# A change to a kernel

A Trainium2 kernel in raw Bass for eight cores. Each change is traced through the code before it is run; then its result is given, and at the end why.

## The reference

~~~python
import jax, jax.numpy as jnp
from jax import lax
import numpy as np
D_MODEL = 1024
BATCH = 4
SEQ = 8192
DEPTH = 1
CHUNK = 64
MIX_WIDTH = D_MODEL
CONV_WIDTH = MIX_WIDTH // 2
CONV_GROUPS = 8
CONV_K = 3
GMLP_WIDTH = MIX_WIDTH - CONV_WIDTH
GMLP_HEADS = 8
GMLP_HEAD_DIM = GMLP_WIDTH // GMLP_HEADS
GMLP_BLOCK = 128
D_FF = 4 * D_MODEL
IN_PROJ = 3 * CONV_WIDTH + 2 * GMLP_WIDTH
EPS = 1e-6
kernel_name = "hybrid_conv_gmlp_parallel_block"
def rmsnorm(x, g):
    xf = x.astype(jnp.float32)
    y = xf * lax.rsqrt(jnp.mean(xf * xf, axis=-1, keepdims=True) + EPS)
    return (y * g.astype(jnp.float32)).astype(x.dtype)
def layernorm(x, g, b):
    xf = x.astype(jnp.float32)
    mu = jnp.mean(xf, axis=-1, keepdims=True)
    xc = xf - mu
    y = xc * lax.rsqrt(jnp.mean(xc * xc, axis=-1, keepdims=True) + EPS)
    return (y * g.astype(jnp.float32) + b.astype(jnp.float32)).astype(x.dtype)
def causal_depthwise_conv(z, w):
    s = z.shape[1]
    zp = jnp.pad(z, ((0, 0), (CONV_K - 1, 0), (0, 0)))
    y = zp[:, 0:s] * w[:, 0]
    for k in range(1, CONV_K):
        y = y + zp[:, k:k + s] * w[:, k]
    return y
def spatial_gating(v, w_s, b_s):
    bsz, s, _ = v.shape
    nb = s // GMLP_BLOCK
    idx = jnp.arange(GMLP_BLOCK)
    mask = (idx[None, :] // CHUNK) <= (idx[:, None] // CHUNK)
    w = jnp.where(mask[None], w_s, jnp.zeros_like(w_s))
    vb = v.reshape(bsz, nb, GMLP_BLOCK, GMLP_HEADS, GMLP_HEAD_DIM)
    out = jnp.einsum('hij,bnjhd->bnihd', w, vb)
    out = out + jnp.transpose(b_s)[None, None, :, :, None]
    return out.reshape(bsz, s, GMLP_WIDTH)
def setup_inputs(seed: int = 0) -> dict:
    key = jax.random.key(seed)
    ks = jax.random.split(key, 16)
    f32 = jnp.float32
    nrm = lambda k, shape, scale: (jax.random.normal(k, shape, f32) * scale)
    return {
        "x": jax.random.normal(ks[0], (BATCH, SEQ, D_MODEL), f32),
        "norm1_g": 1.0 + nrm(ks[1], (DEPTH, D_MODEL), 0.02),
        "w_in": nrm(ks[2], (DEPTH, D_MODEL, IN_PROJ), D_MODEL ** -0.5),
        "conv_w": nrm(ks[3], (DEPTH, CONV_WIDTH, CONV_K), CONV_K ** -0.5),
        "gmlp_ln_g": 1.0 + nrm(ks[4], (DEPTH, GMLP_WIDTH), 0.02),
        "gmlp_ln_b": nrm(ks[5], (DEPTH, GMLP_WIDTH), 0.02),
        "gmlp_ws": nrm(ks[6], (DEPTH, GMLP_HEADS, GMLP_BLOCK, GMLP_BLOCK), GMLP_BLOCK ** -0.5),
        "gmlp_bs": 1.0 + nrm(ks[7], (DEPTH, GMLP_HEADS, GMLP_BLOCK), 0.02),
        "out_norm_conv_g": 1.0 + nrm(ks[8], (DEPTH, CONV_WIDTH), 0.02),
        "out_norm_gmlp_g": 1.0 + nrm(ks[9], (DEPTH, GMLP_WIDTH), 0.02),
        "w_out": nrm(ks[10], (DEPTH, MIX_WIDTH, D_MODEL), MIX_WIDTH ** -0.5),
        "norm2_g": 1.0 + nrm(ks[11], (DEPTH, D_MODEL), 0.02),
        "w_up": nrm(ks[12], (DEPTH, D_MODEL, D_FF), D_MODEL ** -0.5),
        "w_down": nrm(ks[13], (DEPTH, D_FF, D_MODEL), D_FF ** -0.5),
        "final_g": 1.0 + nrm(ks[14], (D_MODEL,), 0.02),
    }
def reference(x, norm1_g, w_in, conv_w, gmlp_ln_g, gmlp_ln_b, gmlp_ws, gmlp_bs,
              out_norm_conv_g, out_norm_gmlp_g, w_out, norm2_g, w_up, w_down, final_g):
    c = CONV_WIDTH
    for l in range(DEPTH):
        h = rmsnorm(x, norm1_g[l])
        p = jnp.einsum('bsd,de->bse', h, w_in[l])
        b_gate = p[..., 0:c]
        c_gate = p[..., c:2 * c]
        xc = p[..., 2 * c:3 * c]
        u = p[..., 3 * c:3 * c + GMLP_WIDTH]
        v = p[..., 3 * c + GMLP_WIDTH:]
        y_a = b_gate * causal_depthwise_conv(c_gate * xc, conv_w[l])
        v = layernorm(v, gmlp_ln_g[l], gmlp_ln_b[l])
        y_b = u * spatial_gating(v, gmlp_ws[l], gmlp_bs[l])
        y = jnp.concatenate([rmsnorm(y_a, out_norm_conv_g[l]),
                             rmsnorm(y_b, out_norm_gmlp_g[l])], axis=-1)
        x = x + jnp.einsum('bse,ed->bsd', y, w_out[l])
        h2 = rmsnorm(x, norm2_g[l])
        a = jax.nn.relu(jnp.einsum('bsd,df->bsf', h2, w_up[l]))
        x = x + jnp.einsum('bsf,fd->bsd', a * a, w_down[l])
    return rmsnorm(x, final_g)
~~~

## The kernel

This version passes the check below. Parts that the changes do not touch are left out, as marked.

~~~python
import contextlib
import random
import numpy as np
import concourse.bass as bass
import concourse.mybir as mybir
from concourse.bass_utils import run_bass_kernel_spmd
F32 = mybir.dt.float32
BF16 = mybir.dt.bfloat16
F16 = mybir.dt.float16
ALU = mybir.AluOpType
AF = mybir.ActivationFunctionType
NCORES = 8
# ... lines 13 to 15 left out
TOK = SEQ * BATCH // NCORES
MT = 512
NMT = TOK // MT
NGRP = NMT // 2
# ... lines 20 to 22 left out
KB = 1024
ENGS = ("pe", "act", "dve", "pool", "sp")
DMA_FIRST, DMA_LAT = 2.3, {"sp": 2.0, "act": 2.0, "pool": 3.5}
class Op:
    __slots__ = ("eng", "fn", "dma_key", "deps", "needs_inc", "sem", "semval", "waits", "idx", "occ", "dur",
# ... lines 28 to 36 left out
    def keys(self):
        return [("ps", id(self))]
# ... lines 39 to 41 left out
    def rearrange(self, *a, **k):
        return Late(self.bank, lambda t: self.fn(t).rearrange(*a, **k))
    def ap(self):
        return self.fn(self.bank.phys)
# ... lines 46 to 48 left out
    def __init__(self, rate=310e3):
        self.rate, self.t, self.work = rate, DMA_FIRST, {"sp": [], "pool": [], "act": []}
# ... lines 51 to 72 left out
class Sched:
# ... lines 74 to 78 left out
    def add(self, eng, fn, reads=(), writes=(), occ=0.1, dur=None, dma_key=None, nbytes=0, key=None, banks=(), margin=0.0,
            packet=1.0, group=None):
        op = Op()
        op.margin, op.packet = margin, packet
        op.eng, op.fn, op.dma_key, op.idx, op.nbytes = eng, fn, dma_key, len(self.ops), nbytes
        op.occ = occ
        op.dur = occ + 0.09 if dur is None else dur
        op.key, op.fixed = op.idx if key is None else key, key is not None
        op.banks = banks
        op.opens = None
        for b in banks:
            if not b.ops:
                op.opens = b
            b.ops.append(op)
            b.left += 1
        op.deps, op.needs_inc, op.sem, op.semval, op.waits = [], False, None, None, []
        deps = {}
        for k in reads:
            for w in self.last_w.get(k, ()):
                deps[id(w)] = w
        for k in writes:
            joins = group is not None and self.groups.get(k, (None, None))[0] == group
            for w in self.groups[k][1] if joins else list(self.last_w.get(k, ())) + self.readers.get(k, []):
                deps[id(w)] = w
        for k in reads:
            self.readers.setdefault(k, []).append(op)
        for k in writes:
            if group is not None and self.groups.get(k, (None, None))[0] == group:
                self.last_w[k].append(op)
                continue
            self.groups[k] = (group, list(self.last_w.get(k, ())) + self.readers.get(k, []))
            self.last_w[k] = [op]
            self.readers[k] = []
        deps.pop(id(op), None)
        op.deps = list(deps.values())
        self.ops.append(op)
        return op
# ... lines 116 to 150 left out
    def replay(self, order, late, lat=0.12):
        t_free = {e: 0.0 for e in ENGS}
        queues, cold, end = Queues(), 3.4, 0.0
        for o in order:
# ... lines 155 to 158 left out
            occ = o.occ
# ... lines 160 to 212 left out
    def place(self, ops, phys, lat=0.12):
# ... lines 214 to 231 left out
        while True:
# ... lines 233 to 261 left out
            occ = op.occ
# ... lines 263 to 286 left out
        keys = []
# ... lines 288 to 307 left out
    def emit(self, eng, e):
        waited = {}
        for op in self.by_eng[eng]:
# ... lines 311 to 321 left out
            if op.dma_key is not None:
# ... lines 323 to 325 left out
class Arena:
    def __init__(self, nc, base):
        self.nc, self.base = nc, base
    def buf(self, name, off, shape, dt):
        esz = 4 if dt == F32 else 2
        n = int(np.prod(shape))
        t = self.nc.alloc_sbuf_tensor_at(name, [128] + list(shape), dt, offset=self.base + off)
        return Buf(t, off, n * esz // shape[0])
# ... lines 334 to 338 left out
    def keys(self, i=0, n=1):
        a = self.off + i * self.stride
        b = self.off + (i + n) * self.stride
        return [("sb", p) for p in range(a // KB, (b + KB - 1) // KB)]
def build_program():
    nc = bass.Bass("TRN2", target_bir_lowering=False)
    S = Sched()
    def din(name, shape):
        return nc.dram_tensor(name, shape, F32, kind="ExternalInput").ap()
    xN = din("xN", [NMT, 4, 128, 1024])
    xT = din("xT", [NMT, 128, 8 * MT])
# ... lines 350 to 352 left out
    bsf_d = din("bsf", [128, 4, 128])
    wst_d = din("wst", [128, 8, 128])
    wv_d = din("wv", [128, 8, 512])
    wcxb_d = din("wcxb", [4, 128, 8 * 3 * 128])
    wu_d = din("wu", [128, 8, 512])
    wo_d = din("wo", [2, 128, 4 * 1024])
    wup_d = din("wup", [16, 128, 2048])
# ... lines 360 to 369 stand in the diff
        ar = Arena(nc, base)
        PS = [es.enter_context(nc.psum_tensor(f"PS{i}", [128, MT], F32)) for i in range(8)]
        PRM = ar.buf("PRM", 0, [NPRM], F32)
        ONESD = ar.buf("ONESD", 256, [128], BF16)
        ONESE = ar.buf("ONESE", 512, [128], BF16)
        ONE1 = ar.buf("ONE1", 768, [64], F16)
        SMALL = ar.buf("SMALL", 1 * KB, [64], F32)
        BIAS = ar.buf("BIAS", 2 * KB, [4, 128], F32)
        WST = ar.buf("WST", 4 * KB, [8, 128], F16)
        EPST = SMALL[:, 0:1]
        LNS, LNR, WMEAN = SMALL[:, 4:8], SMALL[:, 8:12], SMALL[:, 16:24]
        SSX, SS1, SSF = SMALL[:, 36:40], SMALL[:, 40:44], SMALL[:, 48:56]
        o = 6
        WV = ar.buf("WV", o * KB, [8, 512], F16)
        WCXB = [ar.buf(f"WCXB{c}", (o + 8 + 6 * c) * KB, [8, 3, 128], F16) for c in range(4)]
        WU = ar.buf("WU", (o + 32) * KB, [8, 512], F16)
        DUMP = [ar.buf(f"DUMP{i}", (o + 40 + i) * KB, [MT], BF16) for i in range(2)]
        DUMPW = ar.buf("DUMPW", (o + 40) * KB, [2, MT], BF16)
        Z = ar.buf("Z", (o + 42) * KB, [4, 640], F32)
        YA = ar.buf("YA", (o + 52) * KB, [4, MT], F32)
        YB = ar.buf("YB", (o + 60) * KB, [4, MT], F32)
        SQ = [ar.buf(f"SQ{i}", (o + a) * KB, [4, MT], BF16) for i, a in enumerate((78, 68))]
        YN = ar.buf("YN", (o + 68) * KB, [7, 4, MT // 2], F16)
        HT = [ar.buf("HT0", (o + 126) * KB, [8, MT], F16), ar.buf("HT1", (o + 82) * KB, [8, MT], F16)]
# ... lines 394 to 400 stand in the diff
        STC = [ar.buf(f"STC{i}", (o + a) * KB, [4, 3, 128], F32) for i, a in enumerate((134, 142, 182, 166, 174))]
        WO = ar.buf("WO", (o + 166) * KB, [7, 4, MT], F16)
        VH = ar.buf("VH", (o + 194) * KB, [4, MT], F16)
        RU = [ar.buf(f"RU{i}", (o + 8 * i) * KB, [7, 4, 128], F16) for i in range(6)]
        RD = [ar.buf(f"RD{i}", (o + 8 * i) * KB, [8, 512], F16) for i in range(6)]
        A2 = ar.buf("A2", (o + 48) * KB, [8, 7, MT], BF16)
        SN = [ar.buf(f"SN{i}", (o + a) * KB, [3, MT], F32) for i, a in enumerate((104, 142, 182))]
        SN4 = ar.buf("SN4", (o + 110) * KB, [MT], F32)
        DUMPF = ar.buf("DUMPF", (o + 112) * KB, [2, MT], BF16)
        H2 = ar.buf("H2", (o + 114) * KB, [7, 4, MT], F16)
        R = [ar.buf("RA", (o + 150) * KB, [8, MT], F32), ar.buf("RB", (o + 166) * KB, [8, MT], F32)]
        GFR = ar.buf("GFR", (o + 188) * KB, [2, MT], F32)
        assert base + (o + 200) * KB <= nc.sbuf_top
        XH = YB[:, 0, 0:8 * HW].rearrange("p (k j) -> p k j", k=8)
        RSH = YB[:, 1, 0:HW]
        CH = YB[:, 2, 0:4 * HW].rearrange("p (c j) -> p c j", c=4)
        ZH = YB[:, 3, 0:4 * HW].rearrange("p (c j) -> p c j", c=4)
        HQ = [ar.buf("HQ0", (o + 68) * KB, [8, HW], BF16), ar.buf("HQ1", (o + 69) * KB, [8, HW], F16)]
        SQH, HH = HQ[0][:, :, :], HQ[1][:, :, :]
        WSB = [ar.buf(f"WSB{i}", (o + 150 + 2 * i) * KB, [MT], F32) for i in range(3)]
# ... lines 421 to 427 left out
        def nxt(name, n):
            v = rot.get(name, 0)
            rot[name] = (v + 1) % n
            return v
# ... lines 432 to 434 left out
        def pe(bank, mms, reads):
            def fn(e):
                ins = None
                for (o_, l, r, st, sp) in mms:
                    ins = e.matmul(real(o_), lhsT=l, rhs=r, start=st, stop=sp, skip_group_check=True)
                return ins
            occ = sum(max(r.shape[-1], 64) for (_o, _l, r, _s, _p) in mms) / 2370.0
            S.add("pe", fn, reads=reads, writes=bank.keys(), occ=occ, dur=occ + 0.2, banks=[bank])
        def act(out, in_, func, reads, writes, n=MT, **kw):
            aps = sum(1 for v in kw.values() if not isinstance(v, (int, float)))
            S.add("act", lambda e: e.activation(out=out, in_=real(in_), func=func, **kw), reads=reads, writes=writes,
                  occ=(n / 1.2 + 100 + 70 * aps) / 1000, dur=(n / 1.2 + 290 + 70 * aps) / 1000,
                  banks=[in_.bank] if isinstance(in_, Late) else [])
        def dve(fn, reads, writes, n=MT, rate=1, src=None):
            S.add("dve", fn, reads=reads, writes=writes, occ=(n / rate + 90) / 960,
                  dur=(n / rate + 237) / 960, banks=[src.bank] if isinstance(src, Late) else [])
        def tt(out, in0, in1, op, reads, writes, n=MT, rate=1):
            dve(lambda e: e.tensor_tensor(out=out, in0=real(in0), in1=in1, op=op), reads, writes, n, rate, in0)
        def stt(out, in0, scalar, in1, op0, op1, reads, writes, n=MT):
            dve(lambda e: e.scalar_tensor_tensor(out=out, in0=real(in0), scalar=scalar, in1=in1, op0=op0, op1=op1),
                reads, writes, n + 53, 1, in0)
        def scale(ap, col, keys, n):
            dve(lambda e: e.tensor_scalar(out=ap, in0=ap, scalar1=col, scalar2=None, op0=ALU.mult), keys + CONST,
                keys, n, 4)
        def dma(eng, out, in_, reads, writes, dkey, nbytes, key=None, margin=0.5, packet=1.0):
            S.add(eng, lambda e: e.dma_start(out=out, in_=in_), reads=reads, writes=writes, dma_key=dkey,
                  nbytes=nbytes, occ={"sp": 0.6, "act": 0.5, "pool": 1.0}[eng], key=key, margin=margin, packet=packet)
        def rstd(out_ap, bank, n, writes, in_ap=None, reads=None):
            act(out_ap, bank[:, 0:n] if in_ap is None else in_ap, AF.Ln,
                (bank.keys() if reads is None else reads) + ONES, writes, n=n, bias=EPST, scale=1.0)
            act(out_ap, out_ap, AF.Exp, writes, writes, n=n, scale=-0.5)
        def halve(q, n):
            h = n // 2
            tt(q[:, 0:h, :], q[:, 0:h, :], q[:, h:n, :], ALU.add, q.keys(0, n), q.keys(0, h), n=h * MT, rate=2)
        def warm(reads, n):
            bank = bank8()
            pe(bank, [(bank[:, 0:128], ONESD[:, :], ONESD[:, :], True, True)] * n, ONES + reads)
        def stats(src, q, n, ones, rows=2, first=False):
            bank = bank8()
            for j in range(0, n, 2):
                act(q[:, j:j + 2, :], src[:, j:j + 2, :], AF.Square, src.keys(j, 2), q.keys(j, 2), n=2 * MT)
            while n > rows:
                halve(q, n)
                n //= 2
            for i in range(0, n, 2):
                pe(bank, [(bank[:, :], ones[:, :], q[:, j, :], j == 0, j == n - 1) for j in (i, i + 1)],
                   q.keys(i, 2) + ONES)
                if first:
                    warm(q.keys(i, 2), 8 if i + 2 < n else 52)
            return bank
        def first(n=[-1000]):
            n[0] += 1
            return n[0]
        def load_x(m, chain=None):
            b = X[(m + 1) % 3]
            for j in range(4):
                after = [] if chain is None else chain[-3]
                landed = [("landed", "x", m, j)]
                dma("sp" if m < 3 else "pool", rows(b, j), xN[m, j], after, b.keys(2 * j, 2) + landed,
                    ("xl", m < 3, (m + 1) % 3, j),
                    4 * 128 * 2 * MT, key=first() if m < 3 else None, margin=0.5 if m < 2 else 4.0)
                if chain is not None:
                    chain.append(landed)
        def load_first(js):
            for j in js:
                src = xT[0, :, 2 * MT * j:2 * MT * (j + 1)].rearrange("p (k t) -> p k t", k=2)
                dma("sp", X[1][:, 2 * j:2 * j + 2, :], src, [], X[1].keys(2 * j, 2), ("xf", j), 4 * 128 * 2 * MT,
                    key=first())
        def rows(b, s):
            return b[:, 2 * s:2 * s + 2, :].rearrange("p a n -> p (a n)")
        def turn(out, in_, reads, writes, dkey, nbytes, group=None, margin=1.0):
            S.add("sp", lambda e: e.dma_start_transpose(out=out, in_=in_), reads=reads, writes=writes, dma_key=dkey,
                  nbytes=2.6 * nbytes, occ=0.6, margin=margin, packet=0.7, group=group)
        def squares(b, s, dump, acc, key):
            act(dump[:, :, :], b[:, 2 * s:2 * s + 2, :], AF.Square, b.keys(2 * s, 2), dump.keys(0, 2) + [key],
                n=2 * MT + 170, accum_out=acc)
# ... lines 511 to 520 stand in the diff
            for s in range(4):
# ... lines 522 to 555 stand in the diff
            pe(bank, [(bank[:, 0:HW], ONESD[:, :], SQH[:, k, :], k == 0, k == 7) for k in range(8)],
               HQ[0].keys() + ONES)
            rstd(RSH, bank, HW, YB.keys(1))
            tt(HH, XH, RSH.unsqueeze(1).broadcast_to([128, 8, HW]), ALU.mult, YB.keys(0, 2), HQ[1].keys(), n=8 * HW)
        def halo_c(c):
            w, bank = WCXB[c], bank8()
            pe(bank, [(bank[:, HW * j:HW * (j + 1)], w[:, k, j, :], HH[:, k, :], k == 0, k == 7)
                      for j in range(2) for k in range(8)], HQ[1].keys() + w.keys(0, 8))
            act(CH[:, c, :], bank[:, 0:HW], AF.Identity, bank.keys(), YB.keys(2), n=HW)
            tt(ZH[:, c, :], bank[:, HW:2 * HW], CH[:, c, :], ALU.mult, bank.keys() + YB.keys(2), YB.keys(3), n=HW)
            dve(lambda e: e.tensor_copy(out=Z[:, c, 126:128], in_=ZH[:, c, HW - 2:HW]), YB.keys(3), Z.keys(c), n=2)
        def stage_v(m):
            h = HT[m % 2]
# ... lines 569 to 578 left out
            act(LNR, LNS, AF.Ln, [("lns", t) for t in range(4)] + CONST, [("lnr",)], n=4, bias=EPST, scale=1.0 / 512.0)
            act(LNR, LNR, AF.Exp, [("lnr",)], [("lnr",)], n=4, scale=-0.5)
            for t in range(4):
                act(VH[:, t, :], banks[t][:, :], AF.Identity, banks[t].keys() + [("lnr",)], VH.keys(t),
                    scale=LNR[:, t:t + 1])
        def stage_conv(m, c):
            h, w = HT[m % 2], WCXB[c]
            bC, bX, bB = bank8(), bank8(), bank8()
            nk = 2 if m < 1 else 4
            for k0 in range(0, 8, nk):
                for j, bank in enumerate((bC, bX, bB)):
                    pe(bank, [(bank[:, :], w[:, k, j, :], h[:, k, :], k == 0, k == 7)
                              for k in range(k0, k0 + nk)], h.keys(k0, nk) + w.keys(k0, nk))
            act(Z[:, c, 128:640], bC[:, :], AF.Identity, bC.keys(), Z.keys(c))
            tt(Z[:, c, 128:640], bX[:, :], Z[:, c, 128:640], ALU.mult, bX.keys() + Z.keys(c), Z.keys(c))
            act(YA[:, c, :], Z[:, c, 128:640], AF.Identity, Z.keys(c) + CONST, YA.keys(c), scale=pcol(CW, 3 * c + 2))
            for i in (1, 0):
                stt(YA[:, c, :], Z[:, c, 126 + i:638 + i], pcol(CW, 3 * c + i), YA[:, c, :], ALU.mult, ALU.add,
                    Z.keys(c) + YA.keys(c) + CONST, YA.keys(c))
            tt(YA[:, c, :], bB[:, :], YA[:, c, :], ALU.mult, bB.keys() + YA.keys(c), YA.keys(c))
            act(Z[:, c, 126:128], Z[:, c, 638:640], AF.Identity, Z.keys(c), Z.keys(c), n=2)
        def stage_su(m, c):
            h = HT[m % 2]
# ... lines 602 to 607 left out
            bias_b = BIAS[:, c, :].unsqueeze(1).broadcast_to([128, 4, 128])
            stt(YB[:, c, :].rearrange("p (t i) -> p t i", t=4), bS[:, :].rearrange("p (t i) -> p t i", t=4),
                pcol(GLN, c), bias_b, ALU.mult, ALU.add, bS.keys() + [("BIAS",)] + CONST, YB.keys(c))
            tt(YB[:, c, :], bU[:, :], YB[:, c, :], ALU.mult, bU.keys() + YB.keys(c), YB.keys(c))
        def y_norm(src, q, quads, rows):
            rs = RS1[SQ.index(q)]
            rstd(rs[:, :], stats(src, q, 4, ONESE, rows), MT, rs.keys())
            for i, quad in enumerate(quads):
                ts = slice(i * MT // 2, (i + 1) * MT // 2)
                tt(YN[:, quad, :, :], src[:, :, ts], rs[:, ts].unsqueeze(1).broadcast_to([128, 4, MT // 2]), ALU.mult,
                   src.keys(0, 4) + rs.keys(), YN.keys(quad), n=2 * MT)
        def out_proj(m):
            x = X[(m + 1) % 3]
            for u in range(2):
                def prod(bank, p, first, last):
                    a, b = p
                    pe(bank, [(bank[:, :], YN[:, b, k, 128 * u:128 * u + 128], WO[:, a, k, :], first and k == 0,
                               last and k == 3) for k in range(4)],
                       YN.keys(b) + WO.keys(a))
                def add(h, d_, bank):
                    j = 2 * (2 * h + u) + d_
                    tt(x[:, j, :], bank[:, :], x[:, j, :], ALU.add, bank.keys() + x.keys(j), x.keys(j))
                winograd(prod, add, 0, 1)
                for h in range(2):
                    s = 2 * h + u
                    squares(x, s, DUMPW if m + 1 < NMT else DUMPF, SS1[:, 2 * u + h:2 * u + h + 1], ("ss1", u, h))
                    dma("sp", x1_d[m, s], rows(x, s), x.keys(2 * s, 2), [("x1", m, s)], ("xs", (m + 1) % 3, s),
# ... lines 635 to 637 left out
                for h in range(2):
                    s = 2 * h + u
                    i, ap, hk = normed_rows(x, s, SS1[:, 2 * u + h:2 * u + h + 1], [("ss1", u, h)])
                    dma("act", h2_d[m, 128 * s:128 * s + 128, :], ap, hk, [("h2d", m, s)], ("hs", i), 2 * 128 * 1024)
        def wsum(p, n):
            tt(p[:, 4, :, :], p[:, 3, :, :], p[:, 2, :, :], ALU.add, p.keys(2, 2), p.keys(4), n=4 * n, rate=2)
            tt(p[:, 3:6:2, :, :], p[:, 0:1, :, :].broadcast_to([128, 2, 4, n]), p[:, 3:5, :, :], ALU.subtract,
               p.keys(0) + p.keys(3, 2), p.keys(3) + p.keys(5), n=8 * n, rate=2)
            tt(p[:, 6, :, :], p[:, 1, :, :], p[:, 5, :, :], ALU.add, p.keys(1) + p.keys(5), p.keys(6), n=4 * n, rate=2)
        def combine(p, dst, src, dkeys, reads, margin):
            i, lkey, skey = dkeys
            dma("pool", p[:, 0:4, :, :], src, reads,
                p.keys(0, 4), lkey, 4 * 128 * 2048, margin=margin, packet=1.7)
# ... lines 651 to 663 stand in the diff
        free = list(range(RG))
        cur = {}
        def load_w(n):
            s, kind = free.pop(0), plan[n]
            if kind[0] == "u":
                b = RU[s]
                dma("sp", b[:, :, :, :], wsu_d[kind[1]].rearrange("p (a k n) -> p a k n", a=7, k=4), [("ws", kind[1])],
# ... lines 671 to 696 stand in the diff
                form(5, 0, 4, ALU.subtract)
                form(3, 0, 3, ALU.subtract)
            else:
                form(6, 1, 5, ALU.add)
            return None
        def tsum(v, kf, n, done=[]):
            tt(v(0, 3, 2), v(1, 3, 1), v(2, 4, 1), ALU.subtract, kf(1) + kf(2) + kf(3), kf(0) + kf(2), n=2 * n, rate=2)
            tt(v(5, 6, 1), v(2, 3, 1), v(1, 2, 1), ALU.subtract, kf(1) + kf(2), kf(5), n=n, rate=2)
            tt(v(6, 7, 1), v(4, 5, 1), v(5, 6, 1), ALU.add, kf(4) + kf(5), kf(6) + done, n=n, rate=2)
        def h2_part(g, h):
            m = 2 * g + h
            for kk in range(2):
                q = ((3, 2), (4, 1))[kk][h]
                turn(H2[:, q, :, :], h2_d[m, :, 512 * kk:512 * kk + 512], [("h2d", m, s) for s in range(4)], h2k(q),
                     ("h2t", q), 2 * 512 * 512, margin=4.0)
                for k in range(4):
                    scale(H2[:, q, k, :], pcol(G2, 4 * kk + k), h2k(q, k), MT)
# ... lines 714 to 719 left out
        def h2k(q, k=None):
            a = H2.off + q * 4 * KB
            return [("sb", p) for p in (range(a // KB, a // KB + 4) if k is None else [a // KB + k])]
        def a2k(q, j):
            return [("sb", (A2.off + (q * 7 + j) * KB) // KB)]
        def load_r(g, s, pace=[]):
            for h in range(2):
                m = 2 * g + h
                dma("pool", rows(R[h], s), x1_d[m, s], [("x1", m, s)] + pace, R[h].keys(2 * s, 2), ("rl", h, s),
                    4 * 128 * 2 * MT, margin=4.0)
        def banks_acd():
            return bank8(), bank8(), bank8()
        def up_unit(q, s):
            bA, bC, bD = banks_acd()
            w = RU[s]
            def prod(bank, p, first, last):
                a, b = p
                pe(bank, [(bank[:, :], w[:, a, k, :], H2[:, b, k, :], first and k == 0, last and k == 3)
                          for k in range(4)], h2k(b) + w.keys(a))
            A, C, Dk = bA.keys(), bC.keys(), bD.keys()
            sn = SN[nxt("sn", 3)]
            def add(i, bank):
                tt(sn[:, i, :], bank[:, :], sn[:, i, :], ALU.add, bank.keys() + sn.keys(i), sn.keys(i))
            def snap(i, bank):
                act(sn[:, i, :], bank[:, :], AF.Identity, bank.keys(), sn.keys(i))
# ... lines 745 to 747 left out
            add(2, bD)
# ... lines 749 to 754 left out
            add(1, bC)
            act(A2[:, q, 3, :], sn[:, 2, :], AF.Square, sn.keys(2), a2k(q, 3))
            prod(bA, P7, False, False)
            add(0, bA)
# ... lines 759 to 761 left out
            stt(A2[:, q, 1:3, :], sn[:, 0:2, :], 0.0, sn[:, 0:2, :], ALU.max, ALU.mult, sn.keys(0, 2),
                a2k(q, 1) + a2k(q, 2), n=2 * MT)
            tsum(lambda i, j, d: A2[:, q, i:j:d, :], lambda j: a2k(q, j), MT, [("up", q)])
        def winograd(prod, add, d1, d2):
            bA, bC, bD = banks_acd()
            prod(bA, P1, True, False)
            add(0, d1, bA)
            prod(bD, P2, True, True)
            add(0, d1, bD)
            prod(bC, P5, True, False)
            add(1, d2, bC)
            prod(bA, P6, False, False)
            add(1, d1, bA)
            prod(bC, P3, False, True)
            add(1, d1, bC)
            prod(bA, P7, False, False)
# ... lines 778 to 784 stand in the diff
            def step(p, w, s):
                a, b = p
                bank = chains[s][p]
                pe(bank, [(bank[:, :], A2[:, q, b, 128 * s:128 * s + 128], w[:, q, :], p in (P1, P2, P5) and q == 0,
                           p in (P2, P3, P4) and q == 7) for q in range(8)],
                   [x for q in range(8) for x in a2k(q, b)] + w.keys(0, 8))
                h, d_ = adds[p]
                b, j = R[h], 2 * s + d_
# ... lines 793 to 805 stand in the diff
                    finish(s)
        def gains(g, s):
            for h in (1, 0):
                squares(R[h], s, DUMPF, SSF[:, 2 * s + h:2 * s + h + 1], ("ssf", s, h))
                rstd_rows(SSF[:, 2 * s + h:2 * s + h + 1], 1, [("ssf", s, h)], [("ssf", s, h)])
        def piece(g, s, after):
            for h in (1, 0):
                b = R[h]
                for d_ in range(2):
                    j = 2 * s + d_
                    stt(b[:, j, :], b[:, j, :], SSF[:, 2 * s + h:2 * s + h + 1], GFR[:, d_, :], ALU.mult, ALU.mult,
                        b.keys(j) + GFR.keys(d_) + [("ssf", s, h)] + after, b.keys(j))
                dma("sp", oN[2 * g + h, s], rows(b, s), b.keys(2 * s, 2), [("out", 2 * g + h, s)], ("os", h, s),
                    4 * 128 * 2 * MT)
        load_first(range(2))
        dma("sp", XH, xh, [], YB.keys(0), ("misc", 4), 128 * KB, key=first())
        dma("sp", PRM[:, :], prm_d, [], [("prm",)], ("misc", 0), 4 * 128 * NPRM, key=first())
        load_first(range(2, 4))
        x0 = X[1]
        gate = [x0.keys(2), x0.keys(4), x0.keys(6)]
        stage = [3, 4, 2, 0, 1]
        def wload(dst, src, name, nbytes):
            landed = [("landed",) + name]
            i = stage.pop(0)
            stage.append(i)
            dma("sp", dst[i], src, gate[-3], STG[i].keys(0, 4) + landed, ("w", i), nbytes, key=first())
            gate.append(landed)
            return i
        def consts(e):
            e.memset(ONESD[:, :], 1.0 / D)
# ... lines 836 to 838 left out
        S.add("dve", consts, writes=[("const0",)], occ=0.6)
# ... lines 840 to 842 left out
        first_norm(0, stats(X[1], XQ[0], 8, ONESD, 8, True))
        def gain(out, in_, col, reads, writes, n):
            dve(lambda e: e.tensor_scalar(out=out, in0=in_, scalar1=col, scalar2=None, op0=ALU.mult),
                reads + CONST, writes, n, 2)
# ... lines 847 to 853 left out
        def load_v(j):
            ks = range(4 * j, 4 * j + 4)
            i = wload([b[:, :, :] for b in STG], wv_d[:, 4 * j:4 * j + 4, :], ("v", j), 1024 * KB)
            for k in ks:
                act(DUMP[k % 2][:, :], STG[i][:, k % 4, :], AF.Identity, STG[i].keys(k % 4),
                    DUMP[k % 2].keys() + [("wm", k)],
                    n=MT + 170, accum_out=WMEAN[:, k:k + 1])
            dve(lambda e: e.tensor_scalar(out=WMEAN[:, 4 * j:4 * j + 4], in0=WMEAN[:, 4 * j:4 * j + 4],
                                          scalar1=-1.0 / 512.0, scalar2=None, op0=ALU.mult),
                [("wm", k) for k in ks], [("wm", k) for k in ks], n=4)
            for k in ks:
                dve(lambda e, k=k: e.tensor_scalar(out=WV[:, k, :], in0=STG[i][:, k % 4, :], scalar1=WMEAN[:, k:k + 1],
                                                   scalar2=pcol(G1, k), op0=ALU.add, op1=ALU.mult),
                    STG[i].keys(k % 4) + [("wm", k)] + CONST, WV.keys(k), n=MT, rate=2)
# ... lines 868 to 873 left out
        after = gate[-3]
        for i, (dst, src) in enumerate(((WSF[0], wst_d[:, 0:4, :]), (WSF[1], wst_d[:, 4:8, :]), (BSF, bsf_d))):
            dma("sp", dst, src, after, WSB[i].keys(), ("misc", i + 1), 256 * KB, key=first())
# ... lines 877 to 880 left out
        load_h(1, gate)
        first_norm(1, stats(HT[1], XQ[1], 8, ONESD, 8))
# ... lines 883 to 887 left out
        def bias():
# ... lines 889 to 895 left out
            tt(BIAS[:, :, :], bank[:, :].rearrange("p (c i) -> p c i", c=4),
               PRM[:, BLN:BLN + 4].unsqueeze(2).broadcast_to([128, 4, 128]), ALU.mult, bank.keys() + CONST, [("BIAS",)])
            tt(BIAS[:, :, :], BIAS[:, :, :], BSF, ALU.add, [("BIAS",)] + WSB[2].keys(), [("BIAS",)])
        def late_loads():
            stage[:] = [0, 1, 2]
            for i, kk, mm in ((0, 0, 0), (1, 1, 0), (2, 1, 1), (3, 0, 1)):
                n = wload([b[:, :, :] for b in STG],
                          wo_d[kk].rearrange("p (k n) -> p k n", k=4)[:, :, MT * mm:MT * (mm + 1)], ("o", i), 1024 * KB)
                for k in range(4):
                    if i < 2:
                        gain(WO[:, i, k, :], STG[n][:, k, :], pcol(GCONV, 4 * kk + k), STG[n].keys(k), [WO.keys(i)[k]], MT)
                    else:
                        act(WO[:, i, k, :], STG[n][:, k, :], AF.Identity, STG[n].keys(k) + CONST, [WO.keys(i)[k]],
# ... lines 909 to 921 stand in the diff
        def refill(n):
            for _ in range(n):
                if pos["n"] < len(plan):
                    s = load_w(pos["n"])
                    if s is not None:
                        slots.append(s)
                    pos["n"] += 1
        def up(q):
            (s,) = use(1)
# ... lines 931 to 942 stand in the diff
                if m == 0:
                    if c == 1:
                        continue
                    halo_c(c)
                    if c == 2:
# ... lines 948 to 968 stand in the diff
            if last:
                refill(2)
                up(0)
                up(1)
            else:
# ... lines 974 to 981 stand in the diff
            out_proj(m)
            if not last and m > 0:
                stage_conv(m + 1, 0)
            if m + 3 < NMT:
                load_x(m + 3)
        dma("pool", GFR[:, :, :].rearrange("p a n -> p (a n)"), gfr_d, [], GFR.keys(0, 2), ("gf",), 4 * 128 * 1024)
        done = None
        for g in range(NGRP):
            for p in range(2):
                for q in range(2 if g == 0 and p == 0 else 0, 8):
                    up(q)
                    if p == 0 and q % 2:
                        if done is not None:
                            piece(g - 1, q // 2, [("up", (1, 3, 5, 7)[q // 2])])
                        if g > 0:
                            load_r(g, q // 2)
                        else:
                            for s_ in ((0, 1), (2,), (3,))[q // 2 - 1]:
                                load_r(g, s_, [("up", q - 2)])
                if p == 1 and g + 1 < NGRP:
                    h2_stage(g + 1)
# ... lines 1003 to 1009 stand in the diff
                    gains(g, s)
        S.schedule(PS)
        dma_keys = S.resolve()
        eng_sems = {e_: es.enter_context(nc.semaphore(f"sem_{e_}")) for e_ in ENGS}
        dma_sems = {k: es.enter_context(nc.semaphore("dma_" + "_".join(str(x) for x in k))) for k in dma_keys}
        S.assign(eng_sems, dma_sems)
        block = es.enter_context(nc.Block())
        @block.tensor
        def _(e):
            S.emit("pe", e)
        @block.scalar
        def _(e):
            S.emit("act", e)
        @block.vector
        def _(e):
            S.emit("dve", e)
        @block.gpsimd
        def _(e):
            S.emit("pool", e)
        @block.sync
        def _(e):
            S.emit("sp", e)
            for k in dma_sems:
                if k[0] == "os":
                    e.wait_ge(dma_sems[k], S.final_dma[k])
    return nc
_CACHE = {}
def _host_inputs(inp):
# ... lines 1038 to 1076 left out
    for c in range(NCORES):
        b, half = c // 2, c % 2
# ... lines 1079 to 1089 left out
def kernel(**inputs):
# ... lines 1091 to 1096 left out
    for c in range(NCORES):
        b, half = c // 2, c % 2
        out[b, half * TOK:(half + 1) * TOK, :] = np.asarray(res.results[c]["oN"]).reshape(TOK, D)
    return out
~~~

## The check

Each version is built for the chip and then run in the instruction-level simulator with its race detector on. The run must end, and the outputs must be finite and agree with the reference within bounds. A version can fail by a data race, a semaphore race, a deadlock, NaN or inf, wrong values, a read of memory that it has not written, or a refusal by the build. The simulator fills memory that was never written with NaN and refuses most reads of bytes that still belong to an earlier tile.

## Change 1, to the kernel above

~~~diff
--- before.py
+++ after.py
@@ -360,10 +360,9 @@
     wdn_d = din("wdn", [2, 4, 128, 4096])
     oN = nc.dram_tensor("oN", [NMT, 4, 128, 1024], F32, kind="ExternalOutput").ap()
     x1_d = nc.dram_tensor("x1_s", [NMT, 4, 128, 1024], F32, kind="Internal").ap()
-    rs_d = nc.dram_tensor("rs_s", [NMT, 1, MT], F32, kind="Internal").ap()
     h2_d = nc.dram_tensor("h2_s", [NMT, MT, 1024], F16, kind="Internal").ap()
     wsu_d = nc.dram_tensor("wsu_s", [16, 128, 3584], F16, kind="Internal").ap()
-    wsd_d = nc.dram_tensor("wsd_s", [2, 7, 128, 8, 512], F16, kind="Internal").ap()
+    wsd_d = nc.dram_tensor("wsd_s", [2, 4, 128, 8, 512], F16, kind="Internal").ap()
     es = contextlib.ExitStack()
     with es:
         base = (nc.sbuf_base + 1023) // 1024 * 1024
@@ -394,7 +393,7 @@
         XQ = [ar.buf(f"XQ{i}", (o + a) * KB, [8, MT], BF16) for i, a in enumerate((126, 90))]
         PREP = [ar.buf(f"PREP{i}", (o + a) * KB, [7, 4, 128], F16) for i, a in enumerate((90, 97))]
         RS1 = [ar.buf(f"RS1{i}", (o + a) * KB, [MT], F32) for i, a in enumerate((78, 68))]
-        HTK = [ar.buf(f"HTK{i}", (o + a) * KB, [2, MT], F16) for i, a in enumerate((106, 108, 198))]
+        HTK = [ar.buf(f"HTK{i}", (o + a) * KB, [2, MT], F16) for i, a in enumerate((104, 106, 108, 198))]
         RSX = ar.buf("RSX", (o + 104) * KB, [MT], F32)
         X = [ar.buf(f"X{i}", (o + a) * KB, [8, MT], F32) for i, a in enumerate((134, 110, 150))]
         STG = [ar.buf(f"STG{i}", (o + a) * KB, [4, MT], F32) for i, a in enumerate((134, 142, 182, 166, 174))]
@@ -511,10 +510,15 @@
         def rstd_rows(ap, n, reads, writes):
             act(ap, ap, AF.Ln, reads + ONES, writes, n=n, bias=EPST, scale=1.0 / D)
             act(ap, ap, AF.Exp, writes, writes, n=n, scale=-0.5)
-        def normed_rows(b, s, col, reads):
-            i = nxt("hth", 3)
-            act(HTK[i][:, :, :], b[:, 2 * s:2 * s + 2, :], AF.Identity, b.keys(2 * s, 2) + reads,
-                HTK[i].keys(0, 2), n=2 * MT, scale=col)
+        def normed_rows(b, s, col, reads, x=False):
+            i = nxt("htx", 2) if x else 2 + nxt("hth", 2)
+            if x:
+                dve(lambda e: e.tensor_scalar(out=HTK[i][:, :, :], in0=b[:, 2 * s:2 * s + 2, :], scalar1=col,
+                                              scalar2=None, op0=ALU.mult),
+                    b.keys(2 * s, 2) + reads, HTK[i].keys(0, 2), n=2 * MT, rate=2)
+            else:
+                act(HTK[i][:, :, :], b[:, 2 * s:2 * s + 2, :], AF.Identity, b.keys(2 * s, 2) + reads,
+                    HTK[i].keys(0, 2), n=2 * MT, scale=col)
             return i, HTK[i][:, :, :].rearrange("p a n -> p (a n)"), HTK[i].keys(0, 2)
         def x_stats(m):
             b = X[(m + 1) % 3]
@@ -522,34 +526,28 @@
                 squares(b, s, DUMPW, SSX[:, s:s + 1], ("ssx", s))
             keys = [("ssx", s) for s in range(4)]
             rstd_rows(SSX, 4, keys, keys)
-        def load_h(m, chain=None):
+        def load_h(m, chain):
             h = HT[m % 2]
             for k in range(0, 8, 4):
                 landed = [("landed", "h", m, k)]
                 dma("pool", h[:, k:k + 4, :], xT[m, :, MT * k:MT * (k + 4)].rearrange("p (k t) -> p k t", k=4),
-                    chain[-3] if chain else [], h.keys(k, 4) + landed, ("hl", m % 2, k), 4 * 128 * 4 * MT,
-                    key=first() if m == 1 else None, margin=1.0 if m == 1 else 3.0, packet=1.7)
-                if chain is not None:
-                    chain.append(landed)
+                    chain[-3], h.keys(k, 4) + landed, ("hl", m % 2, k), 4 * 128 * 4 * MT,
+                    key=first(), margin=1.0, packet=1.7)
+                chain.append(landed)
         def x_norm(m):
-            h = HT[m % 2]
-            S.add("sp", lambda e: e.dma_start(out=rs_d[m, 0, :].rearrange("(s p) -> p s", s=4), in_=SSX,
-                                              allow_slow_non_contiguous=True),
-                  reads=[("ssx", s) for s in range(4)], writes=[("rsd", m)], dma_key=("rss",), nbytes=64 * KB, occ=0.6,
-                  margin=1.0)
-            dma("sp", RSX[:, :], rs_d[m].broadcast_to([128, MT]), [("rsd", m)], RSX.keys(), ("rsl",), 256 * KB,
-                margin=1.0)
-            for k in range(0, 8, 2):
-                normalize(h, h, RSX, k, 2)
+            b, h = X[(m + 1) % 3], HT[m % 2]
+            for s in range(4):
+                i, ap, keys = normed_rows(b, s, SSX[:, s:s + 1], [("ssx", s)], True)
+                turn(h[:, :, 128 * s:128 * s + 128], ap, keys, h.keys(0, 8), ("xt", i), 2 * 128 * 1024, group=("ht", m))
         def normalize(out, src, rs, k0, n):
             tt(out[:, k0:k0 + n, :], src[:, k0:k0 + n, :],
                rs[:, :].unsqueeze(1).broadcast_to([128, n, MT]), ALU.mult, src.keys(k0, n) + rs.keys(),
                out.keys(k0, n), n=n * MT)
         def first_norm(m, bank):
-            rs, src = (RS1[0], X[1]) if m == 0 else (RSX, HT[1])
+            rs, src = (RS1[0], X[1]) if m == 0 else (RSX, HT[m % 2])
             rstd(rs[:, :], bank, MT, rs.keys())
             for k in range(0, 8, 2):
-                normalize(HT[m], src, rs, k, 2)
+                normalize(HT[m % 2], src, rs, k, 2)
         def halo():
             act(SQH, XH, AF.Square, YB.keys(0), HQ[0].keys(), n=256)
             bank = bank8()
@@ -651,13 +649,13 @@
             wsum(p, 128)
             dma("sp", dst, p[:, :, :, :], p.keys(0, 7), [("ws", i)], skey, 2 * 128 * 3584, packet=1.4)
         def prep(i, n):
-            if i < 16:
-                dst = wsu_d[i].rearrange("p (a k n) -> p a k n", a=7, k=4)
-                src = wup_d[i].rearrange("p (a k n) -> p a k n", a=4, k=4)
-            else:
-                dst = wsd_d[0, :, :, i - 16, :].rearrange("a p (k n) -> p a k n", k=4)
-                src = wdn_d[0, :, :, 512 * (i - 16):512 * (i - 15)].rearrange("a p (k n) -> p a k n", k=4)
-            combine(PREP[n], dst, src, (i, ("pl", n), ("ps", n)), WO.keys(3) if i < 2 else [], 5.0)
+            combine(PREP[n], wsu_d[i].rearrange("p (a k n) -> p a k n", a=7, k=4),
+                    wup_d[i].rearrange("p (a k n) -> p a k n", a=4, k=4), (i, ("pl", n), ("ps", n)),
+                    WO.keys(3) if i < 2 else [], 5.0)
+        def half(i, pace):
+            p, a, h = i // 8, (0, 1, 3, 2)[i // 2 % 4], i % 2
+            dma("pool", wsd_d[p, a, 64 * h:64 * h + 64].rearrange("p q n -> p (q n)"), wdn_d[p, a, 64 * h:64 * h + 64],
+                pace, [("wd", p, a, h)], ("wh", i % 4), 4 * 64 * 4096, margin=5.0, packet=1.7)
         P1, P2, P3, P4, P5, P6, P7 = (0, 3), (1, 4), (6, 1), (2, 6), (4, 2), (5, 5), (3, 0)
         RG = len(RU)
         ORDER = (P1, P2, P5, P6, P3, P7, P4)
@@ -671,26 +669,15 @@
                     b.keys(0, 7), ("wl", s), 2 * 128 * 3584, margin=3.0, packet=1.4)
                 return s
             b, (_, p, a) = RD[s], kind
-            if kind[0] == "d":
-                dma("sp", b[:, :, :], wsd_d[p, a], [("wd", 1, a)] if p else [("ws", 16 + q) for q in range(8)], b.keys(0, 8), ("wl", s), 2 * 128 * 4096, margin=3.0,
-                    packet=1.4)
-                return s
             cur[a] = s
             def form(i, x, y, op):
                 d, x, y = RD[cur[i]], RD[cur[x]], RD[cur[y]]
                 for q in (0, 4):
                     tt(d[:, q:q + 4, :], x[:, q:q + 4, :], y[:, q:q + 4, :], op, x.keys(q, 4) + y.keys(q, 4),
                        d.keys(q, 4), n=4 * MT, rate=2)
-                keep(i)
-            def keep(i):
-                d = RD[cur[i]]
-                dma("sp", wsd_d[p, i], d[:, :, :], d.keys(0, 8), [("wd", p, i)], ("wk", cur[i]), 2 * 128 * 4096,
-                    packet=1.4)
-            if kind[0] == "r":
-                dma("pool", b[:, :, :], wdn_d[p, a].rearrange("p (q n) -> p q n", q=8), [], b.keys(0, 8), ("wr", s),
-                    4 * 128 * 4096, margin=5.0, packet=1.7)
-                if a != 3:
-                    keep(a)
+            if kind[0] == "d":
+                dma("sp", b[:, :, :], wsd_d[p, a], [("wd", p, a, h) for h in range(2)], b.keys(0, 8), ("wl", s),
+                    2 * 128 * 4096, margin=3.0, packet=1.4)
             elif a == 4:
                 form(4, 3, 2, ALU.add)
             elif a == 5:
@@ -778,7 +765,7 @@
             add(1, d2, bA)
             prod(bA, P4, False, True)
             add(0, d2, bA)
-        def down(raw, finish):
+        def down(finish):
             chains = [{P1: bA, P6: bA, P7: bA, P4: bA, P2: bD, P5: bC, P3: bC}
                       for bA, bC, bD in (banks_acd() for _ in range(4))]
             adds = {P1: (0, 0), P2: (0, 0), P5: (1, 1), P6: (1, 0), P3: (1, 0), P7: (1, 1), P4: (0, 1)}
@@ -793,13 +780,13 @@
                 tt(b[:, j, :], bank[:, :], b[:, j, :], ALU.add, bank.keys() + b.keys(j), b.keys(j))
             together = 7 if finish is None else 3
             for p in ORDER[:together]:
-                n = cur[p[0]] if raw else use(1)[0]
+                n = cur[p[0]]
                 for s in range(4):
                     step(p, RD[n], s)
                 free.append(n)
                 refill(1)
             if finish is not None:
-                ws = [RD[i] for i in use(4)]
+                ws = [RD[cur[p[0]]] for p in ORDER[3:]]
                 for s in range(4):
                     for p, w in zip(ORDER[3:], ws):
                         step(p, w, s)
@@ -909,13 +896,13 @@
                             scale=pcol(GCONV, 4 * kk + k))
             wsum(WO, MT)
             load_x(0, gate)
+            load_h(2, gate)
+            load_x(1, gate)
             load_x(2, gate)
-            load_x(1, gate)
         slots = []
         plan = [i for g in range(NGRP) for p in range(2) for i in
-                [("u", 8 * p + q) for q in range(8)] +
-                ([("d", p, q[0]) for q in ORDER] if (g, p) != (0, 1) else
-                 [("r", p, a) for a in (0, 1, 3, 2)] + [("s", p, a) for a in (4, 5, 6)])]
+                [("u", 8 * p + q) for q in range(8)] + [("d", p, a) for a in (0, 1, 3, 2)] +
+                [("s", p, a) for a in (4, 5, 6)]]
         pos = {"n": 0}
         def use(n):
             return [slots.pop(0) for _ in range(n)]
@@ -931,12 +918,16 @@
             up_unit(q, s)
             free.append(s)
             refill(1)
+        def half_some(m, pace):
+            if m >= 1 and pos["half"] < 16:
+                half(pos["half"], pace)
+                pos["half"] += 1
         def prep_some(m):
-            if m >= 1 and pos["prep"] < 24:
+            if m >= 1 and pos["prep"] < 16:
                 n = pos["prep"]
                 prep(n, n % 2)
                 pos["prep"] += 1
-        pos["prep"] = 0
+        pos["prep"] = pos["half"] = 0
         for m in range(NMT):
             last = m + 1 == NMT
             for c in range(1, 4):
@@ -948,21 +939,27 @@
                         bias()
                 if m != 1 or c >= 2:
                     stage_conv(m, c)
-                if c == 1:
+                if c == 1 and m in (2, 3, 4):
                     prep_some(m)
+                if c == 2:
+                    half_some(m, YA.keys(c))
+            if m == 1:
+                first_norm(2, stats(HT[0], XQ[1], 8, ONESD, 8))
             y_norm(YA, SQ[0], (3, 2), 2 if m else 4)
             if last:
                 refill(4)
             for c in range(4):
                 stage_su(m, c)
-                if c in (0, 2) or c == 1 and m < 4:
+                if c == 2 or c == 0 and m > 1:
                     prep_some(m)
+                if c == 1 or c == 3 and m in (2, 3):
+                    half_some(m, YB.keys(c))
             if last:
                 h2_part(0, 1)
                 h2_sums()
             if m == 0:
                 late_loads()
-            if m + 2 < NMT:
+            if 0 < m < NMT - 2:
                 x_stats(m + 2)
             y_norm(YB, SQ[1], (4, 1), 2 if m else 4)
             tsum(lambda i, j, d: YN[:, i:j:d, :, :], lambda j: YN.keys(j), 2 * MT)
@@ -974,8 +971,7 @@
                 stage_v(m + 1)
             if m == NMT - 2:
                 h2_part(0, 0)
-            if m + 2 < NMT:
-                load_h(m + 2)
+            if 0 < m < NMT - 2:
                 x_norm(m + 2)
             for c in range(2 if m == 0 else 0):
                 stage_conv(m + 1, c)
@@ -1003,7 +999,7 @@
                 def finish(s):
                     gains(NGRP - 1, s)
                     piece(NGRP - 1, s, [])
-                down(g == 0 and p == 1, finish if g == NGRP - 1 and p == 1 else None)
+                down(finish if g == NGRP - 1 and p == 1 else None)
             done = g
             if g < NGRP - 1:
                 for s in range(4):
~~~

### Trace

1. Hunks, in order.
- Scratch: `rs_d` removed; `wsd_d` shrinks from 7 to 4 matrices per p.
- `HTK`: four 2 KiB buffers at o+104, 106, 108, 198.
- `normed_rows`: new `x` flag. x rows go through DVE into HTK[0..1], h2 rows through ACT into HTK[2..3].
- `load_h`: chain is mandatory. `x_norm`: four row scalings and four SBUF-to-SBUF transposes into HT, key `("xt", i)`, group `("ht", m)`.
- `first_norm`: indexes `HT[m % 2]`.
- `prep`: covers only `wsu_d`. New `half`: DRAM-to-DRAM cast of `wdn_d` into `wsd_d`, semaphores `("wh", i % 4)`.
- `load_w` and `down`: every pass loads 4 matrices and forms 3; slots come from `cur`.
- `late_loads`: order is x0, h2, x1, x2.
- `plan`, `prep_some`, `half_some` and the conditions on `x_stats`, `x_norm` and `first_norm(2)` are changed.

2. Scratch names. Does any reader of `rs_d` or of `wsd_d` index 4..6 survive? `x_norm` held both `rs_d` uses and is rewritten. `keep` and the old `prep` else-branch are gone. The new load `wsd_d[p, a]` runs with a in (0,1,3,2). Closed.

3. HTK[0] covers o+104..106, the same bytes as RSX. RSX is used by `first_norm(1)` and, at m=1, `first_norm(2)`. HTK[0] is first written by `x_norm(3)`, traced later at m=1. Both buffers name the KB key at o+104, so the DVE write waits for the normalize reads. PREP[1] ends at 104 and VH at 198, so neither meets an HTK buffer. SN[0] at 104..110 is used later under the same keys.

4. Who provides each HT tile?
- Tile 0: `first_norm(0)`.
- Tile 1: `load_h(1, gate)` and `first_norm(1)`.
- Tile 2: `load_h(2, gate)` writes HT[0]. It is traced in `late_loads` at m=0, after the conv and su stages of tile 0, so it waits for the HT[0] readers.
- Then, at m=1, `first_norm(2, stats(HT[0], XQ[1], 8, ONESD, 8))` runs before `stage_v(2)`. It picks RSX and HT[0], and normalizes in place.
- Tiles 3..7: `0 < m < NMT - 2` with NMT = 8 gives m=1..5, hence m+2 = 3..7. Every tile is covered once.

5. Is x present for `x_stats(3)` at m=1? `load_x(3)` is traced at the end of m=0 into X[(3+1)%3] = X[1], after out_proj(0). At m=5, `x_stats(7)` reads X[2], loaded by `load_x(7)` at the end of m=4. Closed by the keys of X.

6. DVE scaling: `out=HTK[i]` is F16 [128,2,512], the input is F32 in SBUF, and `scalar1=SSX[:, s:s+1]` is a [P,1] pointer. The Trainium skill's VectorE page allows such a scalar. The lambda's `i`, `b`, `s` and `col` are locals of one call, so no late binding occurs. The reads include `("ssx", s)`, last written by the Exp in `rstd_rows`; the next tile's squares wait for these readers.

7. Transpose: input [128 tokens, 1024], output `h[:, :, 128*s:128*s+128]` = [128,8,128]. The h2 call maps [512,512] to [128,4,512], so out[p,k,t] = in[t,128k+p]; the new call fits the same map. The dtype is 2 bytes, 128 is a multiple of 16, and the destination is SBUF with 256-byte offsets, as the Trainium skill's DMA page asks. That page forbids two transposing streams in flight. Every printed transpose goes through `turn` on "sp", so there is one stream. Whether the builder accepts a strided output is not visible in the printed lines.

8. The group. Could the second transpose lose its wait on the old HT readers? On the first, `self.groups[k] = (group, last_w + readers)` saves them and `last_w = [op]`. The next three join: their dependencies are the saved list and they append to `last_w`. A matmul reading HT depends on all four. `("ht", m)` differs per tile. The four outputs are disjoint column ranges.

9. Semaphore `("xt", i)`: i alternates 0,1,0,1. The third scaling writes HTK[0] and so waits for the first transpose, its reader, before the third transpose can issue. One DMA per semaphore is in flight. `("hs", i)` has i = 2,3 and is chained the same way.

10. `half`, counted: m=1 gives 0,1; m=2 gives 2,3,4; m=3 gives 5,6,7; m=4..7 give two each, up to 15. Sixteen calls cover p = 0..1, a = (0,1,3,2), h = 0..1. Each copies [64,4096] F32 to [64,4096] F16, issued from pool, where a cast is legal. The d load waits on both `("wd", p, a, h)`.

11. Semaphore `("wh", i % 4)` has no buffer of its own. Can halves i and i+4 be in flight together? The DMA page warns that two DMAs on one semaphore can satisfy a wait early. The `pace` reads make the half a reader of YA(2), YB(1) or YB(3), and that range's next writer waits for it.
- 8→12: half 8 reads YA(2) at m=4, the YA(2) writer of m=5 waits for it, and half 12 reads YA(2) at m=6. Strict.
- 7→11: half 7 reads YB(3) at m=3, so the su(4,3) write waits. Half 11 follows su(5,1), which follows `y_norm(YB)` of m=4, which reads all of YB. Strict.
- 0→4: half 0 guards YA(2), whose m=2 write waits for it. Half 2 waits for that tile's last YA(2) write, and half 4 comes behind half 2 on pool. The wait at half 2 therefore orders half 0's completion before half 4's issue. This rests on pool keeping 2 before 4.
- 1→5 goes through half 3, 2→6 through half 5, 3→7 through half 6, 4→8 through half 7, 5→9 through half 8, 6→10 through half 9.

The scheduler lines are left out. The traced order has the needed one first, and conv(2,2) is ready well before su(2,3). No overlap follows from the printed lines.

12. `prep` count: c==1 at m=2,3,4 gives 3; c==2 at m=1..7 gives 7; c==0 at m=2..7 gives 6. The total is 16. PREP[0] overlaps XQ[1] (90..98) at m=1, and both use the same keys. At m=7 `refill(4)` reads ws 0..3, with 14 already prepared; u4..u7 are traced after all 16.

13. Slots. RG=6. `refill(4)` and `refill(2)` load u0..u5. up(0)..up(7) then refill u6, u7, d0, d1, d3, d2, s4, s5, so `free` is never empty. `down` reads cur[0] for P1, frees it and refills s6, whose `form(6, 1, 5)` reads cur[1] and cur[5], both still held. s5 formed 5 = 0-4 and 3 = 0-3 before slot 0 was freed. The other six frees take u0..u5, so the next pass starts alike. Only u entries return `s`, so `use(1)` never pops a d.

14. Last pass: `together` is 3. After P1, s6 fills; then the plan is exhausted and `refill` does nothing. `ws` = cur of 5, 6, 3, 2, all unfreed. The formulas equal `wsum`: 4=3+2, 3=0-3, 5=0-4, 6=1+5. Both p halves of `wdn_d` share the q,n layout, as the removed p=0 `prep` shows.

15. `late_loads` chain: load_h(2) waits for `chain[-3]`, x0 row block 1; load_x(1) starts on x0 block 3, then h2 parts. These wait only on earlier-traced work, so no cycle follows from the dependencies.

16. Weighing: no certain fault appears. The riskiest new access is the shared `("wh", i % 4)` semaphore, closed by the `pace` read of the next half on pool. Next is the strided SBUF-to-SBUF transpose, closed for ordering by the group branch and for legality by dtype, alignment and single stream. The forecast is a pass, with residual risk in the unseen scheduler and in the transpose builder.

Verdict before the run: it passes the check (chance of passing: 82 in 100).

### Result

The version passed the check. It also gave the right result on a Trainium2 chip.

## Why change 1 passed

A near version produced NaN or inf:

~~~text
NonfiniteError: wsd_s has 524288 nan elements, 100%
~~~

From that version to this one (the hunks that bear on the fault; 5 others are left out):

~~~diff
--- before.py
+++ after.py
@@ -919,11 +919,10 @@
             free.append(s)
             refill(1)
-        def half_some(m):
-            for i in range(2):
-                if m >= 1 and pos["half"] < 16:
-                    half(pos["half"], [("landed", "x", min(m + 2, NMT - 1), 3)])
-                    pos["half"] += 1
+        def half_some(m, pace):
+            if m >= 1 and pos["half"] < 16:
+                half(pos["half"], pace)
+                pos["half"] += 1
         def prep_some(m):
-            if m >= 2 and pos["prep"] < 16:
+            if m >= 1 and pos["prep"] < 16:
                 n = pos["prep"]
                 prep(n, n % 2)
@@ -939,8 +938,12 @@
                     if c == 2:
                         bias()
-                if m != 1 or c >= 1:
+                if m != 1 or c >= 2:
                     stage_conv(m, c)
-                if c == 1:
+                if c == 1 and m in (2, 3, 4):
                     prep_some(m)
+                if c == 2:
+                    half_some(m, YA.keys(c))
+            if m == 1:
+                first_norm(2, stats(HT[0], XQ[1], 8, ONESD, 8))
             y_norm(YA, SQ[0], (3, 2), 2 if m else 4)
             if last:
@@ -948,8 +951,8 @@
             for c in range(4):
                 stage_su(m, c)
-                if c in (0, 2):
+                if c == 2 or c == 0 and m > 1:
                     prep_some(m)
-                if c == 3:
-                    half_some(m)
+                if c == 1 or c == 3 and m in (2, 3):
+                    half_some(m, YB.keys(c))
             if last:
                 h2_part(0, 1)
~~~

The place most easily broken is the fill of `wsd_d`: every `("d", p, a)` load needs two `half` calls, so 2 × 4 × 2 = 16 must be issued before the tile loop ends. No line asserts this. Dependencies go by recorded writers, so a load whose block has no writer gets no wait and simply runs.

In this version `half_some` is called at `c == 2` of the conv loop for m = 1..7 (7), at `c == 1` of the su loop for m = 1..7 (7), and at `c == 3` for m = 2 and 3 (2). That makes 16.

The near version called it only at `c == 3`, two halves each, for m = 1..7. That makes 14, halves 0 to 13. Halves 14 and 15 are p = 1, a = 2, h = 0 and 1, so `wsd_d[1, 2]` stayed unwritten. The load `b[:, :, :]` from `wsd_d[p, a]` covers 128 × 8 × 512 = 524288 elements, exactly the message's count, and "100%" says both halves were missing. The deciding rule, never-written memory is NaN, is the check's; the count comes from the code. A chip run of the near version was not run.

The `prep` calls reach 16 in both versions; the near one would reach 18 without its cap.

The trace in hindsight. The forecast was right. Step 10 decided it: it counted 16 calls of `half`, covering every p, a and h, and noted that the load waits on both `("wd", p, a, h)`. Step 12 did the same for `prep` with 3 + 7 + 6 = 16. 

The pass settles that the builder accepts the strided transpose output of step 7, and the chip run gave right values with it. It also settles that the simulator's detector saw no overlap on `("wh", i % 4)`. Step 11 rested partly on the left-out scheduler lines: it assumed that pool keeps half 2 ahead of half 4. Step 7 left the builder's view of the strided output open.

To carry over. When a scratch tensor is filled piecewise by calls scattered over a loop behind a counter, count the calls over all trips against the pieces later loads read. A missing writer creates no dependency, so nothing waits or complains until the read.
